# A change to a kernel

A Trainium2 kernel in Tile for eight cores. Each change is traced through the code before it is run; then its result is given, and at the end why.

## The inputs

From the reference program:

~~~python
D_MODEL = 1024
BATCH = 1
SEQ = 256
DEPTH = 1
DEC_BATCH = 1
DEC_SEQ = 256
PAST_LEN = 128
N_META = 16
GRID_W = 64
CONV_WIDTH = 512
CONV_GROUPS = 8
CONV_KERNEL = 3
N_HEADS = 8
N_KV_HEADS = 2
Q_PER_KV = N_HEADS // N_KV_HEADS
HEAD_DIM = 64
AXIS_DIM = HEAD_DIM // 2
ROPE_THETA = 10000.0
Q_BLOCK = 128
ATTN_WIDTH = N_HEADS * HEAD_DIM
KV_WIDTH = N_KV_HEADS * HEAD_DIM
MIX_WIDTH = CONV_WIDTH + ATTN_WIDTH
IN_WIDTH = 3 * CONV_WIDTH + ATTN_WIDTH + 2 * KV_WIDTH
IN_SPLITS = [CONV_WIDTH, 2 * CONV_WIDTH, 3 * CONV_WIDTH,
             3 * CONV_WIDTH + ATTN_WIDTH, 3 * CONV_WIDTH + ATTN_WIDTH + KV_WIDTH]
PEER_HEADS = 8
PEER_NKEYS = 128
PEER_EXPERTS = PEER_NKEYS * PEER_NKEYS
PEER_QDIM = 256
PEER_HALF = PEER_QDIM // 2
PEER_TOPK = 16
PEER_CHUNK = 256
EPS = 1e-6
kernel_name = 'hymba_conv_gqa_peer_encoder'
_drawn_inputs = setup_float32
def setup_float32(seed: int = 0) -> dict:
    key = jax.random.key(0)
    ks = jax.random.split(key, 16)
    nrm = jax.random.normal
    f32 = jnp.float32
    return {
        'x_prompt': nrm(ks[0], (BATCH, SEQ, D_MODEL), f32),
        'x_sample': nrm(ks[1], (DEC_BATCH, DEC_SEQ, D_MODEL), f32),
        'meta_tokens': nrm(ks[2], (N_META, D_MODEL), f32),
        'norm_mix_g': 1.0 + 0.05 * nrm(ks[3], (DEPTH, D_MODEL), f32),
        'w_in': nrm(ks[4], (DEPTH, D_MODEL, IN_WIDTH), f32) * D_MODEL ** -0.5,
        'conv_w': nrm(ks[5], (DEPTH, CONV_KERNEL, CONV_WIDTH), f32) * CONV_KERNEL ** -0.5,
        'q_norm_g': 1.0 + 0.05 * nrm(ks[6], (DEPTH, HEAD_DIM), f32),
        'k_norm_g': 1.0 + 0.05 * nrm(ks[7], (DEPTH, HEAD_DIM), f32),
        'conv_out_g': 1.0 + 0.05 * nrm(ks[8], (DEPTH, CONV_WIDTH), f32),
        'attn_out_g': 1.0 + 0.05 * nrm(ks[9], (DEPTH, ATTN_WIDTH), f32),
        'w_out': nrm(ks[10], (DEPTH, MIX_WIDTH, D_MODEL), f32) * MIX_WIDTH ** -0.5,
        'norm_ffn_g': 1.0 + 0.05 * nrm(ks[11], (DEPTH, D_MODEL), f32),
        'peer_wq': nrm(ks[12], (DEPTH, D_MODEL, PEER_HEADS * PEER_QDIM), f32) * D_MODEL ** -0.5,
        'peer_subkeys': nrm(ks[13], (DEPTH, PEER_HEADS, 2, PEER_NKEYS, PEER_HALF), f32) * PEER_HALF ** -0.5,
        'peer_u': nrm(ks[14], (DEPTH, PEER_EXPERTS, D_MODEL), f32) * D_MODEL ** -0.5,
        'peer_v': nrm(ks[15], (DEPTH, PEER_EXPERTS, D_MODEL), f32) * 0.25,
    }
def setup_float32(seed=0):
    import zlib
    import numpy as np
    out = dict(_drawn_inputs(seed))
    spreads = {}
    factors = {}
    for name, (base, spread) in spreads.items():
        noise = np.random.default_rng([zlib.crc32(name.encode()), seed]).standard_normal(out[name].shape)
        drawn = base * np.exp(spread * noise) if base else spread * noise
        out[name] = __import__('jax').numpy.asarray(drawn.astype(out[name].dtype))
    for name, factor in factors.items():
        out[name] = (out[name] * factor).astype(out[name].dtype)
    return out
def setup_inputs():
    return {k: jnp.asarray(v).astype(jnp.bfloat16) for k, v in setup_float32(0).items()}
~~~

## The kernel

This version passes the check below. Parts that the changes do not touch are left out, as marked.

~~~python
import math
import numpy as np
import ml_dtypes
import concourse.bass as bass
import concourse.tile as tile
from concourse import mybir
from concourse.kernels.custom_comms.mesh import (
    tile_mesh_allgather_device,
    tile_mesh_alltoall_device,
    tile_mesh_reducescatter_device,
)
AF = mybir.ActivationFunctionType
OP = mybir.AluOpType
AX = mybir.AxisListType
BF = mybir.dt.bfloat16
F32 = mybir.dt.float32
EPS = 1e-6
ALL = ("core_a", "core_b", "hbm")
GROUPS = [list(range(8))]
def input_shard_spec():
    return {
        "conv_w": (None, None, ALL),
        "conv_out_g": (None, ALL),
        "attn_out_g": (None, ALL),
        "w_out": (None, None, ALL),
        "norm_ffn_g": (None, ALL),
        "peer_wq": (None, None, ALL),
        "peer_subkeys": (None, ALL, None, None, None),
        "peer_u": (None, ALL, None),
        "peer_v": (None, ALL, None),
    }
# ... lines 32 to 44 stand in the diff
    t = np.arange(256)
    ang = np.zeros((64, 256))
# ... lines 47 to 61 stand in the diff
    ident_np, consts_np = _tables()
    ident_d = nc.inline_tensor(ident_np, name="ident_table")
    consts_d = nc.inline_tensor(consts_np, name="mix_consts")
    pid = nc.sync.partition_id()
    x_in = [ins["x_prompt"], ins["x_sample"]]
    w_in = ins["w_in"]
    pools = []
    def open_pool(cm):
        p = cm.__enter__()
        pools.append(cm)
        return p
    sb = open_pool(tc.sbuf_pool(name="sb", bufs=1))
    pre_cm = tc.sbuf_pool(name="pre", bufs=1)
    pre = pre_cm.__enter__()
    pst_cm = tc.sbuf_pool(name="prestream", bufs=2)
    pst = pst_cm.__enter__()
    ident = sb.tile([128, 128], BF, name="ident")
    nc.sync.dma_start(out=ident[:], in_=ident_d[:, :])
    ident = ident[:]
    gin = pre.tile([128, 8], BF, name="gin")
    nc.gpsimd.dma_start(out=gin[:], in_=ins["norm_mix_g"][0, :].rearrange("(k p) -> p k", p=128), allow_slow_non_contiguous=True)
    xraw = pre.tile([128, 4, 1024], BF, name="xraw")
    for i in range(4):
        s, h = divmod(i, 2)
        nc.sync.dma_start(out=xraw[:, i, :], in_=x_in[s][0, h * 128 : (h + 1) * 128, :])
    xmeta = pre.tile([16, 1024], BF, name="xmeta")
    nc.gpsimd.dma_start(out=xmeta[:], in_=ins["meta_tokens"][:, :])
    wsb = pre.tile([128, 8, 3, 2, 64], BF, name="wsb")
    wv = w_in[0].rearrange("(k p) n -> p k n", p=128)
    kvi = pid // 4
    starts = [[512 + pid * 64, 1536 + pid * 64], [1024 + pid * 64, 2048 + kvi * 64], [pid * 64, 2176 + kvi * 64]]
# ... lines 93 to 120 stand in the diff
    nc.sync.dma_start(out=wout[64:128], in_=wo[1])
    xs = pre.tile([128, 4, 128], BF, name="xs")
    for s in range(2):
        nc.sync.dma_start(
# ... lines 125 to 207 stand in the diff
    sq = pre.tile([128, 2, 528], BF, name="sq")
# ... lines 209 to 364 stand in the diff
    po_ = open_pool(tc.sbuf_pool(name="post", bufs=1, reuse_waits="tile"))
    st = open_pool(tc.sbuf_pool(name="poststream", bufs=2, reuse_waits="tile"))
    rt = open_pool(tc.sbuf_pool(name="route", bufs=4, reuse_waits="tile"))
# ... lines 368 to 379 stand in the diff
    Hs = po_.tile([128, 16, 512], BF, name="Hs")
    Gi = [po_.tile([128, 8, 256], BF, name=f"Gi{tt}") for tt in range(4)]
    Ss, JRs, last_exp = [], [], []
    def norms(s):
        c2 = slice(2 * s, 2 * s + 2)
# ... lines 385 to 392 stand in the diff
        psl = pw_.tile([128, 256], F32, tag="w", name="psl")
# ... lines 394 to 406 stand in the diff
            nc.vector.tensor_tensor(
                xn[:, 2 * g : 2 * g + 2, cs],
                hall[:, s, 2 * g : 2 * g + 2, 0:256],
                hrb[:, cs].unsqueeze(1).broadcast_to([128, 2, 256]),
                op=OP.mult,
            )
    def route(tt):
        S = Ss[tt]
        A = rt.tile([128, 2, 16], F32, name="A")
        S2 = rt.tile([128, 2, 128], F32, name="Sx")
        for p in range(2):
            nc.vector.max(out=A[:, p, 0:8], in_=S[:, p, :])
        for p in range(2):
            nc.vector.match_replace(out=S2[:, p, :], in_to_replace=A[:, p, 0:8], in_values=S[:, p, :], imm_value=-3.0e38)
        for p in range(2):
            nc.vector.max(out=A[:, p, 8:16], in_=S2[:, p, :])
        nA = rt.tile([128, 2], F32, name="nA")
        nc.vector.tensor_scalar(out=nA[:], in0=A[:, :, 0], scalar1=-1.0, scalar2=None, op0=OP.mult)
        Ex = rt.tile([128, 2, 128], BF, name="Ex")
        W = rt.tile([128, 2, 4], F32, name="W")
        for p in range(2):
            nc.scalar.activation(Ex[:, p, :], S[:, p, :], AF.Exp, bias=nA[:, p : p + 1])
            nc.scalar.activation(W[:, p, :], A[:, p, 0:4], AF.Exp, bias=nA[:, p : p + 1])
        C = rt.tile([128, 100], F32, name="C")
        nc.vector.tensor_tensor(
            C[:, 0:64].rearrange("p (r k) -> p r k", r=4),
            A[:, 0, 0:4].unsqueeze(2).broadcast_to([128, 4, 16]),
            A[:, 1, :].unsqueeze(1).broadcast_to([128, 4, 16]),
            op=OP.add,
        )
        nc.vector.tensor_tensor(
            C[:, 64:100].rearrange("p (k r) -> p k r", k=3),
            A[:, 1, 0:3].unsqueeze(2).broadcast_to([128, 3, 12]),
            A[:, 0, 4:16].unsqueeze(1).broadcast_to([128, 3, 12]),
            op=OP.add,
        )
        T = rt.tile([128, 16], F32, name="T")
        C2 = rt.tile([128, 100], F32, name="C2")
        nc.vector.max(out=T[:, 0:8], in_=C[:])
        nc.vector.match_replace(out=C2[:], in_to_replace=T[:, 0:8], in_values=C[:], imm_value=-3.0e38)
        nc.vector.max(out=T[:, 8:16], in_=C2[:])
        nT = rt.tile([128, 1], F32, name="nT")
        nc.vector.tensor_scalar(out=nT[:], in0=T[:, 0:1], scalar1=-1.0, scalar2=None, op0=OP.mult)
        Zt = rt.tile([128, 16], F32, name="Zt")
        Z = rt.tile([128, 1], F32, name="Z")
        last_exp.append(nc.scalar.activation(Zt[:], T[:], AF.Exp, bias=nT[:], accum_out=Z[:]))
        mx = rt.tile([128, 1], F32, name="mx")
        nc.vector.tensor_reduce(out=mx[:], in_=A[:].rearrange("p a k -> p (a k)"), axis=AX.X, op=OP.max, apply_absolute_value=True)
        th = rt.tile([128, 1], F32, name="th")
        nc.vector.scalar_tensor_tensor(out=th[:], in0=mx[:], scalar=-float(2.0**-21), in1=T[:, 15:16], op0=OP.mult, op1=OP.add)
        tau = rt.tile([128, 2, 4], F32, name="tau")
        nc.vector.tensor_scalar(out=tau[:], in0=A[:, :, 0:4], scalar1=th[:], scalar2=-1.0, op0=OP.subtract, op1=OP.mult)
        E1x = rt.tile([128, 128], BF, name="E1x")
        nc.vector.scalar_tensor_tensor(out=E1x[:], in0=S[:, 0, :], scalar=A[:, 0, 3:4], in1=Ex[:, 0, :], op0=OP.is_lt, op1=OP.mult)
        nc.vector.reciprocal(Z[:], Z[:])
        Wz = rt.tile([128, 2, 4], F32, name="Wz")
        nc.vector.tensor_scalar(out=Wz[:], in0=W[:], scalar1=Z[:], scalar2=None, op0=OP.mult)
        JI = rt.tile([128, NROW, 2, 128], BF, name="JI")
        for r in range(4):
            eng = nc.gpsimd if r < 3 else nc.vector
            eng.tensor_scalar(out=JI[:, r, 1, :], in0=S[:, 0, :], scalar1=A[:, 0, r : r + 1], scalar2=Wz[:, 0, r : r + 1], op0=OP.is_equal, op1=OP.mult)
        for r in range(3):
            eng = nc.gpsimd if r < 2 else nc.vector
            eng.tensor_scalar(out=JI[:, 4 + r, 0, :], in0=S[:, 1, :], scalar1=A[:, 1, r : r + 1], scalar2=Wz[:, 1, r : r + 1], op0=OP.is_equal, op1=OP.mult)
        for r in range(4):
            nc.vector.scalar_tensor_tensor(out=JI[:, r, 0, :], in0=S[:, 1, :], scalar=tau[:, 0, r : r + 1], in1=Ex[:, 1, :], op0=OP.is_ge, op1=OP.mult)
        for r in range(3):
            nc.vector.scalar_tensor_tensor(out=JI[:, 4 + r, 1, :], in0=S[:, 0, :], scalar=tau[:, 1, r : r + 1], in1=E1x[:], op0=OP.is_ge, op1=OP.mult)
        JR = st.tile([8 * NROW, 16, 256], BF, name="JR")
        tile_mesh_alltoall_device(
            tc, JR[:], JI[:].rearrange("p r a n -> p r (a n)"), "R (S t) r c -> S (R r) t c", replica_groups=GROUPS, stream=f"ji{tt % 2}"
        )
        JRs.append(JR)
    def gates(tt):
        JR = JRs[tt]
        Gs = st.tile([128, 128, 16], BF, name="Gs")
        for q in range(4):
            pgt = pg.tile([128, 4, 128], F32, name="pgt")
            for l in range(4):
                t = q * 4 + l
                nc.tensor.matmul(pgt[:, l, :], lhsT=JR[:, t, 0:128], rhs=JR[:, t, 128:256], start=True, stop=True)
            dst = Gs[:, :, q * 4 : (q + 1) * 4]
            src = pgt[:].rearrange("p t i -> p i t")
            if q % 2 == 0:
                nc.vector.tensor_copy(dst, src)
            else:
                nc.scalar.copy(dst, src)
        tile_mesh_alltoall_device(
            tc, Gi[tt][:], Gs[:].rearrange("p (s i) t -> p s (i t)", s=8), "R p S f -> S p R f", replica_groups=GROUPS, stream=f"g{tt % 2}"
        )
    NRAW = 8
    def expert(e):
# ... lines 499 to 501 left out
        if e < NRAW:
            nc.scalar.copy(Hs[:, e, :], pt[:])
        else:
            g = nc.scalar.activation(Hs[:, e, :], pt[:], AF.Gelu)
            dep(g, last_exp[-1], NOSYNC, "act table order")
    def value(tt):
        ts_ = slice(tt * 128, (tt + 1) * 128)
        a = st.tile([128, 16, 8, 16], BF, name="a")
        nc.vector.tensor_tensor(
            a[:], Hs[:, :, ts_].rearrange("p e (r t) -> p e r t", r=8), Gi[tt][:].rearrange("p r (e t) -> p e r t", e=16), op=OP.mult
        )
        part = st.tile([128, 1024], BF, name="part")
        for hh in range(2):
# ... lines 515 to 519 left out
            nc.scalar.copy(part[:, hh * 512 : (hh + 1) * 512], pvt[:])
        red = st.tile([128, 128], BF, name="red")
        tile_mesh_reducescatter_device(tc, red[:], part[:], "R t (S d) -> S t d", replica_groups=GROUPS)
        nc.vector.tensor_tensor(red[:], red[:], hres[:, tt, :], op=OP.add)
        fin = st.tile([128, 8, 128], BF, name="fin")
        tile_mesh_allgather_device(tc, fin[:], red[:], "R t d -> S t R d", replica_groups=GROUPS, stream="fin")
        s, h = divmod(tt, 2)
        nc.sync.dma_start(out=outs[s][0, h * 128 : (h + 1) * 128, :], in_=fin[:].rearrange("p r d -> p (r d)"))
    with tc.manual_schedule(engines={mybir.EngineType.PE}):
# ... lines 529 to 536 left out
        vview = ins["peer_v"][0].rearrange("(e p) d -> p e d", p=128)
        for q in range(8):
            d = nc.sync.dma_start(out=vsb[:, q * 2 : (q + 1) * 2, :], in_=vview[:, q * 2 : (q + 1) * 2, :])
            dep(d, red, SYNC, "after the exchange of h")
        for tt in range(4):
            route(tt)
# ... lines 543 to 547 left out
        for e in range(0, NRAW, 2):
            g = nc.scalar.activation(Hs[:, e : e + 2, :], Hs[:, e : e + 2, :], AF.Gelu)
            dep(g, last_exp[-1], NOSYNC, "act table order")
        value(0)
        gates(3)
        for tt in range(1, 4):
            value(tt)
    for cm in reversed(pools):
        cm.__exit__(None, None, None)
~~~

## The check

Each version is built for the chip and then run in the instruction-level simulator with its race detector on. The run must end, and the outputs must be finite and agree with the reference within bounds. A version can fail by a data race, a semaphore race, a deadlock, NaN or inf, wrong values, a read of memory that it has not written, or a refusal by the build. The simulator fills memory that was never written with NaN and refuses most reads of bytes that still belong to an earlier tile. Tile gives a tile its slot at its first write; tiles of one tag take their slots in the order in which the code first writes them, while other ready work may be reordered; a deadlock over slots is found when the kernel is built. The race detector takes semaphore waits and drains, with what follows from them, as order. Queue order serves between TensorE's matmuls and transposes, except in the row-tile case below; on another engine it does not order a compute instruction's write after an earlier compute instruction's read, whatever the distance. It also counts as data races, when nothing orders them, two engines on one PSUM bank and 32-partition quadrant, reads included; two matmuls from different row tiles of one tiling mode into one bank and quadrant; and two Pool instructions in which different Q7 cores both read or both write the same 16 partitions, the cores being counted from each operand's start partition. A wait on an engine's compute instruction covers its earlier compute instructions. Most reads of SBUF or PSUM bytes last written under another tensor's name are refused, padding included.

## Change 1, to the kernel above

~~~diff
--- before.py
+++ after.py
@@ -32,13 +32,10 @@
 def _tables():
     bf = ml_dtypes.bfloat16
     ident = np.eye(128, dtype=np.float32)
-    blk = np.zeros((128, 128), np.float32)
-    blk[:64, :64] = 1.0
-    blk[64:, 64:] = 1.0
-    rot = np.zeros((128, 128), np.float32)
+    rot = np.zeros((64, 64), np.float32)
     for b in range(2):
         for i in range(16):
-            m = 64 + b * 32 + i
+            m = b * 32 + i
             rot[m + 16, m] = -1.0
             rot[m, m + 16] = 1.0
     freqs = 10000.0 ** (-np.arange(0, 32, 2, dtype=np.float64) / 32)
@@ -47,15 +44,7 @@
     for i in range(16):
         ang[i] = ang[i + 16] = (t // 64) * freqs[i]
         ang[32 + i] = ang[48 + i] = (t % 64) * freqs[i]
-    cos = np.ones((128, 528), np.float32)
-    sin = np.zeros((128, 528), np.float32)
-    for s in range(2):
-        cos[64:, s * 256 : (s + 1) * 256] = np.cos(ang)
-        sin[64:, s * 256 : (s + 1) * 256] = np.sin(ang)
-    blka = np.zeros((128, 128), np.float32)
-    blka[:64, 64:] = EPS
-    blka[64:, 64:] = 1.0
-    consts = np.concatenate([blk, blka, rot, cos, sin], axis=1).astype(bf)
+    consts = np.concatenate([np.zeros((64, 64)), rot, np.cos(ang), np.sin(ang)], axis=1).astype(bf)
     return ident.astype(bf), consts
 def kernel(tc, ins, outs):
     nc = tc.nc
@@ -93,28 +82,26 @@
     for a in (1, 0, 2):
         for b in range(2):
             nc.sync.dma_start(out=wsb[:, :, a, b, :], in_=wv[:, :, bass.ds(starts[a][b], 64)])
-    consts = pre.tile([128, 1440], BF, name="consts")
-    nc.gpsimd.dma_start(out=consts[:], in_=consts_d[:, :])
-    blk = consts[:, 0:128]
-    blka = consts[:, 128:256]
-    rotm = consts[:, 256:384]
-    cosT = consts[:, 384:912]
-    sinT = consts[:, 912:1440]
+    consts = pre.tile([128, 640], BF, name="consts")
+    nc.gpsimd.dma_start(out=consts[64:128], in_=consts_d[:, :])
+    rotm = consts[:, 0:128]
+    cosT = consts[:, 128:384]
+    sinT = consts[:, 384:640]
     small = pre.tile([128, 8], BF, name="small")
     nc.gpsimd.dma_start(out=small[64:128, 0:1], in_=ins["q_norm_g"][0, :].unsqueeze(1))
     nc.gpsimd.dma_start(out=small[64:128, 1:2], in_=ins["k_norm_g"][0, :].unsqueeze(1))
+    nc.gpsimd.dma_start(out=small[0:64, 4:7], in_=ins["conv_w"][0].rearrange("k c -> c k"), allow_slow_non_contiguous=True)
     nc.gpsimd.dma_start(out=small[0:64, 2:3], in_=ins["conv_out_g"][0, :].unsqueeze(1))
     nc.gpsimd.dma_start(out=small[64:128, 2:3], in_=ins["attn_out_g"][0, :].unsqueeze(1))
     nc.gpsimd.dma_start(out=small[:, 3:4], in_=ins["norm_ffn_g"][0, :].unsqueeze(1))
-    nc.gpsimd.dma_start(out=small[0:64, 4:7], in_=ins["conv_w"][0].rearrange("k c -> c k"), allow_slow_non_contiguous=True)
     uraw = pre.tile([128, 16, 1024], BF, name="uraw")
     uview = ins["peer_u"][0].rearrange("(e p) d -> p e d", p=128)
-    for q in range(8):
-        nc.sync.dma_start(out=uraw[:, q * 2 : (q + 1) * 2, :], in_=uview[:, q * 2 : (q + 1) * 2, :])
-    subk = pre.tile([128, 2, 128], BF, name="subk")
-    nc.sync.dma_start(out=subk[:], in_=ins["peer_subkeys"][0, 0].rearrange("p n c -> n p c"))
-    wq = pre.tile([128, 8, 256], BF, name="wq")
-    nc.sync.dma_start(out=wq[:], in_=ins["peer_wq"][0].rearrange("(k p) n -> p k n", p=128))
+    udma = []
+    def load_u(n):
+        for _ in range(n):
+            q = len(udma)
+            udma.append(nc.sync.dma_start(out=uraw[:, q * 2 : (q + 1) * 2, :], in_=uview[:, q * 2 : (q + 1) * 2, :]))
+    load_u(2)
     wout = pre.tile([128, 8, 128], BF, name="wout")
     wo = ins["w_out"][0].rearrange("(h c p) d -> h p c d", h=2, p=64)
     nc.sync.dma_start(out=wout[0:64], in_=wo[0])
@@ -125,83 +112,109 @@
             out=xs[:, 2 * s : 2 * s + 2, :],
             in_=x_in[s][0].rearrange("(t p) d -> p t d", p=128)[:, :, bass.ds(pid * 128, 128)],
         )
-    epst = sb.tile([128, 1], F32, name="epst")
-    nc.vector.memset(epst[:], EPS)
-    ones = sb.tile([128, 128], BF, name="ones")
+    load_u(2)
+    subk = pre.tile([128, 2, 128], BF, name="subk")
+    nc.sync.dma_start(out=subk[:], in_=ins["peer_subkeys"][0, 0].rearrange("p n c -> n p c"))
+    wq = pre.tile([128, 8, 256], BF, name="wq")
+    nc.sync.dma_start(out=wq[:], in_=ins["peer_wq"][0].rearrange("(k p) n -> p k n", p=128))
+    load_u(4)
+    ones = sb.tile([128, 512], BF, name="ones")
     nc.vector.memset(ones[:], 1.0)
     warm = pre.tile([128, 1], F32, name="warm")
-    nc.scalar.activation(warm[:], epst[:], AF.Sqrt)
+    nc.scalar.activation(warm[:], ones[:, 0:1], AF.Exp)
     smallf = sb.tile([128, 8], F32, name="smallf")
-    nc.vector.tensor_copy(smallf[64:128, 0:2], small[64:128, 0:2])
-    nc.vector.tensor_copy(smallf[:, 2:4], small[:, 2:4])
-    nc.vector.tensor_copy(smallf[0:64, 4:7], small[0:64, 4:7])
+    nc.gpsimd.tensor_copy(smallf[64:128, 0:2], small[64:128, 0:2])
+    nc.gpsimd.tensor_copy(smallf[0:64, 4:7], small[0:64, 4:7])
+    H = slice(64, 128)
+    L = slice(0, 64)
+    dg = pre.tile([128, 2, 128], BF, name="dg")
+    rq = pre.tile([128, 2, 128], BF, name="rq")
+    dcv = pre.tile([64, 3, 64], BF, name="dcv")
+    for b in (1, 0):
+        nc.gpsimd.tensor_scalar(out=dg[H, b, :], in0=ident[H], scalar1=smallf[H, b : b + 1], scalar2=1.0, op0=OP.mult, op1=OP.mult)
+        nc.gpsimd.tensor_scalar(out=rq[H, b, :], in0=rotm[H], scalar1=smallf[H, b : b + 1], scalar2=1.0, op0=OP.mult, op1=OP.mult)
+    for k in range(3):
+        nc.gpsimd.tensor_scalar(out=dcv[:, k, :], in0=ident[L, 0:64], scalar1=smallf[L, 4 + k : 5 + k], scalar2=1.0, op0=OP.mult, op1=OP.mult)
+    nc.gpsimd.tensor_copy(smallf[:, 2:4], small[:, 2:4])
+    vpad = pre.tile([128, 5, 128], BF, name="vpad")
+    nc.gpsimd.memset(vpad[:], 0.0)
+    ub = pre.tile([64, 2, 258], BF, name="ub")
+    nc.gpsimd.memset(ub[:], 0.0)
     uT = sb.tile([128, 16, 8, 128], BF, name="uT")
     weff = sb.tile([128, 8, 256], BF, name="weff")
     hres = sb.tile([128, 4, 128], F32, name="hres")
     vsb = sb.tile([128, 16, 1024], BF, name="vsb")
     hall = sb.tile([128, 2, 8, 264], BF, name="hall")
+    I32 = mybir.dt.int32
+    dep = lambda a, b, cls, why: tc.add_manual_dep(a.ins, b.ins.name, mybir.DependencyInfo(cls, mybir.DependencyReason.DATA), reason=why)
+    NOSYNC = mybir.DependencyClass.NoSync
+    SYNC = mybir.DependencyClass.Sync
+    def rsqrt(pool, v, n, tag):
+        y = pool.tile([128, n], F32, name=f"rs_{tag}")
+        a = pool.tile([128, n], F32, name=f"ra_{tag}")
+        nc.vector.tensor_scalar(out=y[:].bitcast(I32), in0=v.bitcast(I32), scalar1=-0.5, scalar2=1597463007.0, op0=OP.mult, op1=OP.add)
+        for _ in range(3):
+            nc.vector.scalar_tensor_tensor(out=a[:], in0=y[:], scalar=-0.5, in1=y[:], op0=OP.mult, op1=OP.mult)
+            nc.vector.tensor_tensor(a[:], a[:], v, op=OP.mult)
+            nc.vector.scalar_tensor_tensor(out=y[:], in0=a[:], scalar=1.5, in1=y[:], op0=OP.add, op1=OP.mult)
+        return y
+    ms_cm = tc.manual_schedule(engines={mybir.EngineType.PE, mybir.EngineType.Activation, mybir.EngineType.DVE})
+    ms_cm.__enter__()
     pp_cm = tc.psum_pool(name="pp", bufs=1)
     pp = pp_cm.__enter__()
     def bank(i, shape, dt=F32):
         return pp.tile(shape, dt, tag=f"b{i}", name=f"b{i}")
-    def trbank():
-        return pp.tile([128, 8, 128], BF, tag="tr", name="tr", bufs=2)
+    def trbank(shape=[128, 8, 128], dt=BF):
+        return pp.tile(shape, dt, tag="tr", name="tr", bufs=2)
+    sm = bank("s", [128, 512])
+    def warmup(n):
+        for _ in range(n):
+            wu = pp.tile([128, 512], F32, tag="u", name="wu", bufs=2)
+            nc.tensor.matmul(wu[:], lhsT=ones[:, 0:128], rhs=ones[:], start=True, stop=True)
     nu = [0]
-    def u_transposes(n):
-        for _ in range(n):
+    def u_transposes(engs, pool=None, tag="u", bufs=2):
+        for g in engs:
             e = nu[0]
-            if e >= 16:
-                return
             nu[0] += 1
-            ptu = pp.tile([128, 8, 128], BF, tag="u", name="ptu", bufs=1)
+            ptu = (pool or pp).tile([128, 8, 128], BF, tag=tag, name="ptu", bufs=bufs)
             for k in range(8):
                 nc.tensor.transpose(ptu[:, k, :], uraw[:, e, k * 128 : (k + 1) * 128], ident)
-            if e % 2 == 0:
+            if g == "v":
                 nc.vector.tensor_copy(uT[:, e], ptu[:])
             else:
                 nc.scalar.copy(uT[:, e], ptu[:])
-    H = slice(64, 128)
-    L = slice(0, 64)
+    def cols_bc(dst, r, n, out_bank, meta=None):
+        for i in range(n):
+            if i % 2 == 0:
+                nc.vector.tensor_scalar(out=dst[:, i, :], in0=ones[:, 0:128], scalar1=r[:, i : i + 1], scalar2=None, op0=OP.mult)
+            else:
+                nc.scalar.activation(dst[:, i, :], ones[:, 0:128], AF.Copy, scale=r[:, i : i + 1])
+        for i in range(n):
+            if i < 4:
+                nc.tensor.matmul(out_bank[:, i * 128 : (i + 1) * 128], lhsT=dst[:, i, :], rhs=ident, start=True, stop=True)
     xT = pre.tile([128, 8, 528], BF, name="xT")
-    ssq = pre.tile([128, 8], F32, name="ssq")
+    ssq = pre.tile([128, 5], F32, name="ssq")
     nc.vector.memset(ssq[:], 1.0)
+    warmup(4)
     for i in range(4):
         ptr = trbank()
         for k in range(8):
             nc.tensor.transpose(ptr[:, k, :], xraw[:, i, k * 128 : (k + 1) * 128], ident)
+        warmup(2)
         nc.vector.tensor_tensor(xT[:, :, i * 128 : (i + 1) * 128], ptr[:], gin[:].unsqueeze(2).broadcast_to([128, 8, 128]), op=OP.mult)
         junk = pst.tile([128, 1024], BF, name="junk")
         nc.scalar.activation(junk[:], xraw[:, i, :], AF.Square, accum_out=ssq[:, i : i + 1])
     ptr = trbank()
     for k in range(8):
         nc.tensor.transpose(ptr[:, k, 0:16], xmeta[:, k * 128 : (k + 1) * 128], ident[0:16, 0:16])
+    warmup(2)
     nc.vector.tensor_tensor(xT[:, :, 512:528], ptr[:, :, 0:16], gin[:].unsqueeze(2).broadcast_to([128, 8, 16]), op=OP.mult)
     junk = pst.tile([128, 1024], BF, name="junk")
-    nc.vector.scalar_tensor_tensor(out=junk[0:16], in0=xmeta[:], scalar=1.0, in1=xmeta[:], op0=OP.mult, op1=OP.mult, accum_out=ssq[0:16, 4:5])
-    rstd = pre.tile([128, 8], F32, name="rstd")
-    nc.scalar.activation(rstd[:], ssq[:], AF.Sqrt, bias=epst[:], scale=1.0 / 1024)
-    nc.vector.reciprocal(rstd[:], rstd[:])
-    prb = bank(3, [128, 512])
-    pmeta = bank(4, [128, 4, 16])
+    nc.scalar.activation(junk[0:16], xmeta[:], AF.Square, accum_out=ssq[0:16, 4:5])
+    nc.vector.tensor_scalar(out=ssq[:], in0=ssq[:], scalar1=1.0 / 1024, scalar2=EPS, op0=OP.mult, op1=OP.add)
+    rstd = rsqrt(pre, ssq[:], 5, "x")
+    prb = bank(2, [128, 512])
     rcols = pre.tile([128, 5, 128], BF, name="rcols")
-    for i in range(5):
-        n = 128 if i < 4 else 16
-        nc.vector.tensor_scalar(out=rcols[0:n, i, :], in0=ones[0:n, :], scalar1=rstd[0:n, i : i + 1], scalar2=None, op0=OP.mult)
-        if i < 4:
-            nc.tensor.matmul(prb[:, i * 128 : (i + 1) * 128], lhsT=rcols[:, i, :], rhs=ident, start=True, stop=True)
-        else:
-            nc.tensor.matmul(pmeta[:, 3, :], lhsT=rcols[0:16, i, :], rhs=ident[0:16, 0:16], start=True, stop=True)
-    rbc = pre.tile([128, 528], F32, name="rbc")
-    nc.scalar.copy(rbc[:, 0:512], prb[:])
-    nc.scalar.copy(rbc[:, 512:528], pmeta[:, 3, :])
-    cosq = pre.tile([128, 2, 528], BF, name="cosq")
-    sinq = pre.tile([128, 2, 528], BF, name="sinq")
-    rq = pre.tile([128, 2, 128], BF, name="rq")
-    for b in range(2):
-        sc = 0.125 if b == 0 else 1.0
-        nc.gpsimd.tensor_scalar(out=cosq[64:128, b, :], in0=cosT[64:128], scalar1=smallf[64:128, b : b + 1], scalar2=sc, op0=OP.mult, op1=OP.mult)
-        nc.gpsimd.tensor_scalar(out=sinq[64:128, b, :], in0=sinT[64:128], scalar1=sc, scalar2=None, op0=OP.mult)
-        nc.gpsimd.tensor_scalar(out=rq[64:128, b, :], in0=rotm[64:128], scalar1=smallf[64:128, b : b + 1], scalar2=None, op0=OP.mult)
     qk = pre.tile([128, 2, 528], BF, name="qk")
     gv = pre.tile([128, 528], BF, name="gv")
     dsts = [qk[:, 0], qk[:, 1], gv[:]]
@@ -209,156 +222,218 @@
     t1 = pre.tile([128, 2, 528], BF, name="t1")
     t2 = pre.tile([128, 2, 528], BF, name="t2")
     qkf = pre.tile([128, 2, 528], BF, name="qkf")
-    rsk = pre.tile([128, 528], F32, name="rsk")
-    rsq = pre.tile([128, 4], F32, name="rsq")
-    for a in (1, 0, 2):
+    rbc = pre.tile([128, 528], F32, name="rbc")
+    zps = {}
+    def zmm(a):
         zp = bank(a, [128, 512])
+        zps[a] = zp
         for k in range(8):
             lw = wsb[:, k, a].rearrange("p b c -> p (b c)")
             nc.tensor.matmul(zp[:], lhsT=lw, rhs=xT[:, k, 0:512], start=(k == 0), stop=(k == 7))
         for k in range(8):
             lw = wsb[:, k, a].rearrange("p b c -> p (b c)")
-            nc.tensor.matmul(pmeta[:, a, :], lhsT=lw, rhs=xT[:, k, 512:528], start=(k == 0), stop=(k == 7))
-        dst = dsts[a]
-        nc.vector.tensor_tensor(dst[:, 0:512], zp[:], rbc[:, 0:512], op=OP.mult)
-        nc.vector.tensor_tensor(dst[:, 512:528], pmeta[:, a, :], rbc[:, 512:528], op=OP.mult)
-    for b in (1, 0):
-        w = 528 if b == 1 else 512
-        nc.scalar.activation(sq[H, b, 0:w], qk[H, b, 0:w], AF.Square)
-        prt = bank(b, [128, 512])
-        nc.tensor.matmul(prt[:], lhsT=rq[H, b], rhs=qk[H, b, 0:512], start=True, stop=True)
-        if b == 1:
-            pss = bank(3, [128, 512])
-            pxm = bank(4, [128, 4, 16])
-            nc.tensor.matmul(pss[:], lhsT=blk[H], rhs=sq[H, b, 0:512], start=True, stop=True)
-            nc.tensor.matmul(pxm[:, 0], lhsT=blk[H], rhs=sq[H, b, 512:528], start=True, stop=True)
-            nc.tensor.matmul(pxm[:, 1], lhsT=rq[H, b], rhs=qk[H, b, 512:528], start=True, stop=True)
-            nc.scalar.activation(rsk[H, 0:512], pss[H], AF.Sqrt, bias=epst[H], scale=1.0 / 64)
-            nc.scalar.activation(rsk[H, 512:528], pxm[H, 0], AF.Sqrt, bias=epst[H], scale=1.0 / 64)
-            nc.vector.reciprocal(rsk[H], rsk[H])
-            nc.vector.tensor_tensor(t2[H, b, 512:528], pxm[H, 1], sinq[H, b, 512:528], op=OP.mult)
-        else:
-            pqs = bank(3, [128, 4])
-            for i in range(4):
-                nc.tensor.matmul(pqs[:, i : i + 1], lhsT=sq[H, 0, i * 128 : (i + 1) * 128], rhs=ones[H, 0:1], start=True, stop=True)
-            nc.scalar.activation(rsq[:], pqs[:], AF.Sqrt, bias=epst[:], scale=1.0 / 64)
-            nc.vector.reciprocal(rsq[:], rsq[:])
-        nc.vector.tensor_tensor(t1[H, b, 0:w], qk[H, b, 0:w], cosq[H, b, 0:w], op=OP.mult)
-        nc.vector.tensor_tensor(t2[H, b, 0:512], prt[H], sinq[H, b, 0:512], op=OP.mult)
-        if b == 1:
-            nc.vector.tensor_tensor(t1[H, b, 0:w], t1[H, b, 0:w], t2[H, b, 0:w], op=OP.add)
-            nc.vector.tensor_tensor(qkf[H, b, 0:w], t1[H, b, 0:w], rsk[H, 0:w], op=OP.mult)
-        else:
-            nc.vector.tensor_tensor(qkf[H, b, 0:w], t1[H, b, 0:w], t2[H, b, 0:w], op=OP.add)
-    vpad = pre.tile([128, 5, 128], BF, name="vpad")
-    nc.gpsimd.memset(vpad[:], 1.0)
-    ptr = trbank()
+            nc.tensor.matmul(sm[:, a * 16 : a * 16 + 16], lhsT=lw, rhs=xT[:, k, 512:528], start=(k == 0), stop=(k == 7))
+    def zevac(a):
+        nc.vector.tensor_tensor(dsts[a][:, 0:512], zps[a][:], rbc[:, 0:512], op=OP.mult)
+        nc.vector.tensor_tensor(dsts[a][:, 512:528], sm[:, a * 16 : a * 16 + 16], rbc[:, 512:528], op=OP.mult)
+    zmm(1)
+    cols_bc(rcols, rstd, 5, prb)
+    nc.tensor.matmul(sm[:, 48:64], lhsT=rcols[0:16, 4, :], rhs=ident[0:16, 0:16], start=True, stop=True)
+    nc.scalar.copy(rbc[:, 0:512], prb[:])
+    nc.scalar.copy(rbc[:, 512:528], sm[:, 48:64])
+    zevac(1)
+    zmm(0)
+    s2 = lambda ap: ap.rearrange("p (s t) -> p s t", s=2)
+    tb = lambda ap: ap.unsqueeze(1).broadcast_to([64, 2, 256])
+    nc.scalar.activation(sq[H, 1, :], qk[H, 1, :], AF.Square)
+    nc.vector.tensor_tensor(s2(t1[H, 1, 0:512]), s2(qk[H, 1, 0:512]), tb(cosT[H]), op=OP.mult)
+    nc.vector.tensor_tensor(s2(t2[H, 1, 0:512]), s2(qk[H, 1, 0:512]), tb(sinT[H]), op=OP.mult)
+    for i in range(5):
+        lo = i * 128 if i < 4 else 400
+        nc.tensor.matmul(sm[:, 64 + i : 65 + i], lhsT=sq[H, 1, lo : lo + 128], rhs=ones[H, 0:1], start=True, stop=True)
+    prk = bank(0 + 1, [128, 512])
+    nc.tensor.matmul(prk[:], lhsT=dg[H, 1], rhs=t1[H, 1, 0:512], start=True, stop=False)
+    nc.tensor.matmul(prk[:], lhsT=rq[H, 1], rhs=t2[H, 1, 0:512], start=False, stop=True)
+    nc.tensor.matmul(sm[:, 80:96], lhsT=dg[H, 1], rhs=qk[H, 1, 512:528], start=True, stop=True)
+    vk = pre.tile([128, 5], F32, name="vk")
+    nc.vector.tensor_scalar(out=vk[:], in0=sm[:, 64:69], scalar1=1.0 / 64, scalar2=EPS, op0=OP.mult, op1=OP.add)
+    rsk = rsqrt(pre, vk[:], 5, "k")
+    rkc = pre.tile([128, 5, 128], BF, name="rkc")
+    prs = trbank([128, 512], F32)
+    cols_bc(rkc, rsk, 5, prs)
+    nc.tensor.matmul(sm[:, 96:112], lhsT=rkc[:, 4, :], rhs=ident[:, 112:128], start=True, stop=True)
+    zevac(0)
+    zmm(2)
+    rkb = pre.tile([128, 528], F32, name="rkb")
+    nc.scalar.copy(rkb[H, 0:512], prs[H])
+    nc.scalar.copy(rkb[H, 512:528], sm[H, 96:112])
+    nc.gpsimd.tensor_tensor(s2(t1[H, 0, 0:512]), s2(qk[H, 0, 0:512]), tb(cosT[H]), op=OP.mult)
+    nc.vector.tensor_tensor(s2(t2[H, 0, 0:512]), s2(qk[H, 0, 0:512]), tb(sinT[H]), op=OP.mult)
+    nc.scalar.activation(sq[H, 0, 0:512], qk[H, 0, 0:512], AF.Square)
+    nc.vector.tensor_tensor(qkf[H, 1, 0:512], prk[H], rkb[H, 0:512], op=OP.mult)
+    nc.vector.tensor_tensor(qkf[H, 1, 512:528], sm[H, 80:96], rkb[H, 512:528], op=OP.mult)
     for i in range(4):
-        nc.tensor.transpose(ptr[:, i, :], gv[:, i * 128 : (i + 1) * 128], ident)
-    nc.tensor.transpose(ptr[0:16, 4, :], gv[:, 512:528], ident)
-    nc.scalar.copy(vpad[:, 0:4, 64:128], ptr[:, 0:4, 64:128])
-    nc.scalar.copy(vpad[0:16, 4, 64:128], ptr[0:16, 4, 64:128])
-    ymine = pre.tile([128, 512], BF, name="ymine")
-    yall = pre.tile([128, 2, 8, 256], BF, name="yall")
-    def conv():
-        ub = pre.tile([64, 2, 258], BF, name="ub")
-        nc.gpsimd.memset(ub[:], 0.0)
-        gc3 = qk[L, 0, 0:512].rearrange("p (s t) -> p s t", s=2)
-        hc3 = qk[L, 1, 0:512].rearrange("p (s t) -> p s t", s=2)
-        nc.vector.tensor_tensor(ub[:, :, 1:257], gc3, hc3, op=OP.mult)
-        for s in range(2):
-            nc.vector.tensor_tensor(ub[:, s, 0:1], qk[L, 0, 527:528], qk[L, 1, 527:528], op=OP.mult)
-        cv = pre.tile([64, 2, 256], BF, name="cv")
-        nc.vector.tensor_scalar(out=cv[:], in0=ub[:, :, 0:256], scalar1=smallf[L, 4:5], scalar2=None, op0=OP.mult)
-        nc.vector.scalar_tensor_tensor(out=cv[:], in0=ub[:, :, 1:257], scalar=smallf[L, 5:6], in1=cv[:], op0=OP.mult, op1=OP.add)
-        nc.vector.scalar_tensor_tensor(out=cv[:], in0=ub[:, :, 2:258], scalar=smallf[L, 6:7], in1=cv[:], op0=OP.mult, op1=OP.add)
-        cy = pre.tile([64, 512], BF, name="cy")
-        nc.vector.tensor_tensor(cy[:], cv[:].rearrange("p s t -> p (s t)"), gv[L, 0:512], op=OP.mult)
-        csq = pre.tile([64, 512], BF, name="csq")
-        nc.scalar.activation(csq[:], cy[:], AF.Square)
-        pcs = bank(4, [128, 512])
-        nc.tensor.matmul(pcs[:], lhsT=blk[L], rhs=csq[:], start=True, stop=True)
-        crs = pre.tile([64, 512], F32, name="crs")
-        nc.scalar.activation(crs[:], pcs[L], AF.Sqrt, bias=epst[L], scale=1.0 / 64)
-        nc.vector.reciprocal(crs[:], crs[:])
-        nc.vector.scalar_tensor_tensor(out=ymine[L], in0=cy[:], scalar=smallf[L, 2:3], in1=crs[:], op0=OP.mult, op1=OP.mult)
-    conv()
+        nc.tensor.matmul(sm[:, 112 + i : 113 + i], lhsT=sq[H, 0, i * 128 : (i + 1) * 128], rhs=ones[H, 0:1], start=True, stop=True)
+    prq = bank(0, [128, 512])
+    nc.tensor.matmul(prq[:], lhsT=dg[H, 0], rhs=t1[H, 0, 0:512], start=True, stop=False)
+    nc.tensor.matmul(prq[:], lhsT=rq[H, 0], rhs=t2[H, 0, 0:512], start=False, stop=True)
+    vq = pre.tile([128, 4], F32, name="vq")
+    nc.vector.tensor_scalar(out=vq[:], in0=sm[:, 112:116], scalar1=64.0 * EPS, scalar2=None, op0=OP.add)
+    rsq = rsqrt(pre, vq[:], 4, "q")
+    nc.scalar.copy(qkf[H, 0, 0:512], prq[H])
+    zevac(2)
+    nc.gpsimd.tensor_tensor(ub[:, :, 1:257], s2(qk[L, 0, 0:512]), s2(qk[L, 1, 0:512]), op=OP.mult)
     for s in range(2):
-        pT = pre.tile([128, 3, 256], BF, name=f"pT{s}")
-        ppt = pp.tile([128, 3, 256], BF, tag="tr", name="ppt", bufs=2)
+        nc.gpsimd.tensor_tensor(ub[:, s, 0:1], qk[L, 0, 527:528], qk[L, 1, 527:528], op=OP.mult)
+    def scores_att(i):
+        s = i // 2
+        psc = bank(i % 2, [128, 272])
+        nc.tensor.matmul(psc[:, 0:256], lhsT=qkf[H, 0, i * 128 : (i + 1) * 128], rhs=qkf[H, 1, s * 256 : (s + 1) * 256], start=True, stop=True)
+        nc.tensor.matmul(psc[:, 256:272], lhsT=qkf[H, 0, i * 128 : (i + 1) * 128], rhs=qkf[H, 1, 512:528], start=True, stop=True)
+        return psc
+    zs = pre.tile([128, 4], F32, name="zs")
+    prb_ = [None] * 4
+    def softmax(i, psc):
+        nmax = pst.tile([128, 1], F32, name="nmax", bufs=4)
+        nc.vector.tensor_reduce(out=nmax[:], in_=psc[:], axis=AX.X, op=OP.max, negate=True)
+        nb = pst.tile([128, 1], F32, name="nb", bufs=4)
+        nc.vector.tensor_tensor(nb[:], nmax[:], rsq[:, i : i + 1], op=OP.mult)
+        pr = pst.tile([128, 272], BF, name="pr", bufs=4)
+        nc.scalar.activation(pr[:], psc[:], AF.Exp, bias=nb[:], scale=rsq[:, i : i + 1], accum_out=zs[:, i : i + 1])
+        prb_[i] = pr
+    po = bank(2, [128, 4, 128])
+    pT = pre.tile([128, 2, 3, 256], BF, name="pT")
+    def ptrans(s):
+        ppt = trbank([128, 3, 256])
         for h in range(2):
-            i = 2 * s + h
-            psc = bank(1 + h, [128, 272])
-            nc.tensor.matmul(psc[:, 0:256], lhsT=qkf[H, 0, i * 128 : (i + 1) * 128], rhs=qkf[H, 1, s * 256 : (s + 1) * 256], start=True, stop=True)
-            nc.tensor.matmul(psc[:, 256:272], lhsT=qkf[H, 0, i * 128 : (i + 1) * 128], rhs=qkf[H, 1, 512:528], start=True, stop=True)
-            nmax = pst.tile([128, 1], F32, name="nmax", bufs=4)
-            nc.vector.tensor_reduce(out=nmax[:], in_=psc[:], axis=AX.X, op=OP.max, negate=True)
-            nb = pst.tile([128, 1], F32, name="nb", bufs=4)
-            nc.vector.tensor_tensor(nb[:], nmax[:], rsq[:, i : i + 1], op=OP.mult)
-            pr = pst.tile([128, 272], BF, name="pr", bufs=4)
-            nc.scalar.activation(pr[:], psc[:], AF.Exp, bias=nb[:], scale=rsq[:, i : i + 1])
+            pr = prb_[2 * s + h]
             for j in range(2):
                 nc.tensor.transpose(ppt[:, j, h * 128 : (h + 1) * 128], pr[:, j * 128 : (j + 1) * 128], ident)
             nc.tensor.transpose(ppt[0:16, 2, h * 128 : (h + 1) * 128], pr[:, 256:272], ident)
-        nc.vector.tensor_copy(pT[:, 0:2], ppt[:, 0:2])
-        nc.vector.tensor_copy(pT[0:16, 2], ppt[0:16, 2])
-        po = bank(0 if s == 0 else 3, [128, 256])
-        nc.tensor.matmul(po[:], lhsT=vpad[:, 2 * s], rhs=pT[:, 0], start=True, stop=False)
-        nc.tensor.matmul(po[:], lhsT=vpad[:, 2 * s + 1], rhs=pT[:, 1], start=False, stop=False)
-        nc.tensor.matmul(po[:], lhsT=vpad[0:16, 4], rhs=pT[0:16, 2], start=False, stop=True)
-        osq = pst.tile([128, 256], BF, name="osq")
-        nc.scalar.activation(osq[:], po[:], AF.Square)
-        pyn = bank(1 if s == 0 else 2, [128, 256])
-        nc.tensor.matmul(pyn[:], lhsT=blka, rhs=osq[:], start=True, stop=True)
-        yrs = pst.tile([128, 256], F32, name="yrs")
-        nc.scalar.activation(yrs[H], pyn[H], AF.Sqrt, scale=1.0 / 64)
-        nc.vector.reciprocal(yrs[H], yrs[H])
+        nc.vector.tensor_copy(pT[:, s, 0:2], ppt[:, 0:2])
+        nc.scalar.copy(pT[0:16, s, 2], ppt[0:16, 2])
+    ssy = pre.tile([128, 4], F32, name="ssy")
+    ynat = pre.tile([128, 4, 128], BF, name="ynat")
+    ydg = pre.tile([128, 4, 128], BF, name="ydg")
+    vy = pre.tile([128, 4], F32, name="vy")
+    ymine = pre.tile([128, 512], BF, name="ymine")
+    yall = pre.tile([128, 2, 8, 256], BF, name="yall")
+    def attend(s):
+        c2 = slice(2 * s, 2 * s + 2)
+        for h in range(2):
+            i = 2 * s + h
+            hs = slice(h * 128, (h + 1) * 128)
+            nc.tensor.matmul(po[:, i, :], lhsT=pT[:, s, 0, hs], rhs=vpad[:, 2 * s], start=True, stop=False)
+            nc.tensor.matmul(po[:, i, :], lhsT=pT[:, s, 1, hs], rhs=vpad[:, 2 * s + 1], start=False, stop=False)
+            nc.tensor.matmul(po[:, i, :], lhsT=pT[0:16, s, 2, hs], rhs=vpad[0:16, 4], start=False, stop=True)
+        for h in range(2):
+            i = 2 * s + h
+            junk2 = pst.tile([128, 64], BF, name="junk2", bufs=4)
+            nc.scalar.activation(junk2[:], po[:, i, 64:128], AF.Square, accum_out=ssy[:, i : i + 1])
+        nc.vector.tensor_copy(ynat[:, c2, :], po[:, c2, :])
+        nc.vector.scalar_tensor_tensor(out=vy[:, c2], in0=zs[:, c2], scalar=64.0 * EPS, in1=zs[:, c2], op0=OP.mult, op1=OP.mult)
+        nc.vector.tensor_tensor(vy[:, c2], vy[:, c2], ssy[:, c2], op=OP.add)
+        ry = rsqrt(pre, vy[:, c2], 2, f"y{s}")
+        for h in range(2):
+            i = 2 * s + h
+            nc.vector.tensor_scalar(out=ydg[:, i, :], in0=ident, scalar1=ry[:, h : h + 1], scalar2=8.0, op0=OP.mult, op1=OP.mult)
+        pyt = trbank([128, 256], F32)
+        for h in range(2):
+            i = 2 * s + h
+            nc.tensor.matmul(pyt[:, h * 128 : (h + 1) * 128], lhsT=ynat[:, i, :], rhs=ydg[:, i, :], start=True, stop=True)
         cs = slice(s * 256, (s + 1) * 256)
-        nc.vector.scalar_tensor_tensor(out=ymine[H, cs], in0=po[H], scalar=smallf[H, 2:3], in1=yrs[H], op0=OP.mult, op1=OP.mult)
+        nc.scalar.activation(ymine[H, cs], pyt[H], AF.Copy, scale=smallf[H, 2:3])
         tile_mesh_allgather_device(tc, yall[:, s], ymine[:, cs], "R p f -> S p R f", replica_groups=GROUPS, stream=f"y{s}")
-    u_transposes(16)
-    ptr = trbank()
-    subT = pre.tile([128, 2, 128], BF, name="subT")
-    for p in range(2):
-        nc.tensor.transpose(ptr[:, p, :], subk[:, p, :], ident)
-    nc.vector.tensor_copy(subT[:], ptr[:, 0:2, :])
-    wqT = pre.tile([128, 2, 8, 128], BF, name="wqT")
-    for p in range(2):
+    p0 = scores_att(0)
+    p1 = scores_att(1)
+    ptv = trbank()
+    for i in range(4):
+        nc.tensor.transpose(ptv[:, i, :], gv[:, i * 128 : (i + 1) * 128], ident)
+    nc.tensor.transpose(ptv[0:16, 4, :], gv[:, 512:528], ident)
+    softmax(0, p0)
+    softmax(1, p1)
+    nc.scalar.copy(vpad[:, 0:4, 64:128], ptv[:, 0:4, 64:128])
+    nc.scalar.copy(vpad[0:16, 4, 64:128], ptv[0:16, 4, 64:128])
+    pcv = trbank([128, 512], F32)
+    for k in range(3):
+        nc.tensor.matmul(s2(pcv[0:64, :]), lhsT=dcv[:, k, :], rhs=ub[:, :, k : k + 256], start=(k == 0), stop=(k == 2))
+    cy = pre.tile([64, 512], BF, name="cy")
+    nc.vector.tensor_tensor(cy[:], pcv[0:64, :], gv[L, 0:512], op=OP.mult)
+    csq = pre.tile([64, 512], BF, name="csq")
+    ptrans(0)
+    p2 = scores_att(2)
+    p3 = scores_att(3)
+    nc.scalar.activation(csq[:], cy[:], AF.Square)
+    softmax(2, p2)
+    softmax(3, p3)
+    for i in range(4):
+        nc.tensor.matmul(sm[:, 128 + i : 129 + i], lhsT=csq[:, i * 128 : (i + 1) * 128], rhs=ones[L, 0:1], start=True, stop=True)
+    vc = pre.tile([128, 4], F32, name="vc")
+    nc.vector.tensor_scalar(out=vc[:], in0=sm[:, 128:132], scalar1=1.0 / 64, scalar2=EPS, op0=OP.mult, op1=OP.add)
+    rc = rsqrt(pre, vc[:], 4, "c")
+    rcc = pre.tile([128, 4, 128], BF, name="rcc")
+    pcb = trbank([128, 512], F32)
+    cols_bc(rcc, rc, 4, pcb)
+    nc.vector.scalar_tensor_tensor(out=ymine[L], in0=cy[:], scalar=smallf[L, 2:3], in1=pcb[L], op0=OP.mult, op1=OP.mult)
+    attend(0)
+    u_transposes("s")
+    ptrans(1)
+    u_transposes("s")
+    attend(1)
+    u_transposes("svs")
+    def wfold():
         ptr = trbank()
-        for k in range(8):
-            nc.tensor.transpose(ptr[:, k, :], wq[:, k, p * 128 : (p + 1) * 128], ident)
-        nc.scalar.copy(wqT[:, p], ptr[:])
-    for k in range(0, 8, 2):
-        pw = pp.tile([128, 2, 256], F32, tag="tr", name="pw", bufs=2)
-        for kk in range(2):
-            for p in range(2):
-                nc.tensor.matmul(pw[:, kk, p * 128 : (p + 1) * 128], lhsT=wqT[:, p, k + kk, :], rhs=subT[:, p, :], start=True, stop=True)
-        nc.vector.tensor_copy(weff[:, k : k + 2, :], pw[:])
+        subT = pre.tile([128, 2, 128], BF, name="subT")
+        for p in range(2):
+            nc.tensor.transpose(ptr[:, p, :], subk[:, p, :], ident)
+        nc.vector.tensor_copy(subT[:], ptr[:, 0:2, :])
+        wqT = pre.tile([128, 2, 8, 128], BF, name="wqT")
+        for p in range(2):
+            ptr = trbank()
+            for k in range(8):
+                nc.tensor.transpose(ptr[:, k, :], wq[:, k, p * 128 : (p + 1) * 128], ident)
+            if p:
+                nc.scalar.copy(wqT[:, p], ptr[:])
+            else:
+                nc.vector.tensor_copy(wqT[:, p], ptr[:])
+        for k in range(0, 8, 2):
+            pw = trbank([128, 2, 256], F32)
+            for kk in range(2):
+                for p in range(2):
+                    nc.tensor.matmul(pw[:, kk, p * 128 : (p + 1) * 128], lhsT=wqT[:, p, k + kk, :], rhs=subT[:, p, :], start=True, stop=True)
+            nc.vector.tensor_copy(weff[:, k : k + 2, :], pw[:])
     hT = pre.tile([128, 512], BF, name="hT")
-    for s in range(2):
+    phs = []
+    def hslice(s):
         cs = slice(s * 256, (s + 1) * 256)
-        ph = bank(0 if s == 0 else 4, [128, 256])
+        ph = bank(s, [128, 256])
+        phs.append(ph)
+        for i in range(2):
+            nc.tensor.matmul(ph[:, i * 128 : (i + 1) * 128], lhsT=xs[:, 2 * s + i, :], rhs=ident, start=(i == 0), stop=False)
         for c in range(8):
-            nc.tensor.matmul(ph[:], lhsT=wout[:, c, :], rhs=yall[:, s, c, :], start=(c == 0), stop=False)
-        for i in range(2):
-            nc.tensor.matmul(ph[:, i * 128 : (i + 1) * 128], lhsT=xs[:, 2 * s + i, :], rhs=ident, start=False, stop=(i == 1))
+            nc.tensor.matmul(ph[:], lhsT=wout[:, c, :], rhs=yall[:, s, c, :], start=False, stop=(c == 7))
         pay = pst.tile([128, 264], BF, name="pay")
-        nc.vector.memset(pay[:, 256:264].bitcast(F32), 0.0)
         hsq = pst.tile([128, 256], BF, name="hsq")
         nc.scalar.activation(hsq[:], ph[:], AF.Square)
+        nc.vector.memset(pay[:, 256:264].bitcast(F32), 0.0)
         nc.vector.tensor_scalar(out=pay[:, 0:256], in0=ph[:], scalar1=smallf[:, 3:4], scalar2=None, op0=OP.mult)
-        pq = bank(1 + s, [128, 2])
         for i in range(2):
-            nc.tensor.matmul(pq[:, i : i + 1], lhsT=hsq[:, i * 128 : (i + 1) * 128], rhs=ones[:, 0:1], start=True, stop=True)
-        nc.vector.tensor_copy(pay[:, 256:260].bitcast(F32), pq[:])
+            nc.tensor.matmul(sm[:, 136 + 2 * s + i : 137 + 2 * s + i], lhsT=hsq[:, i * 128 : (i + 1) * 128], rhs=ones[:, 0:1], start=True, stop=True)
+        nc.vector.tensor_copy(pay[:, 256:260].bitcast(F32), sm[:, 136 + 2 * s : 138 + 2 * s])
         tile_mesh_allgather_device(
             tc, hall[:, s].bitcast(mybir.dt.uint16), pay[:].bitcast(mybir.dt.uint16), "R p f -> S p R f", replica_groups=GROUPS, stream=f"h{s}"
         )
         nc.scalar.copy(hT[:, cs], ph[:])
-    prs = bank(3, [128, 4, 128], BF)
+    hslice(0)
+    u_transposes("v")
+    hslice(1)
+    wfold()
+    u_transposes("svsvsvsvsv")
+    prs = bank(2, [128, 4, 128], BF)
     for i in range(4):
         nc.tensor.transpose(prs[:, i, :], hT[:, i * 128 : (i + 1) * 128], ident)
     nc.vector.tensor_copy(hres[:], prs[:])
+    ms_cm.__exit__(None, None, None)
     pp_cm.__exit__(None, None, None)
     pst_cm.__exit__(None, None, None)
     pre_cm.__exit__(None, None, None)
@@ -368,12 +443,9 @@
     pw_ = open_pool(tc.psum_pool(name="pw", bufs=4))
     pg = open_pool(tc.psum_pool(name="pg", bufs=2))
     pv = open_pool(tc.psum_pool(name="pv", bufs=2))
-    dep = lambda a, b, cls, why: tc.add_manual_dep(a.ins, b.ins.name, mybir.DependencyInfo(cls, mybir.DependencyReason.DATA), reason=why)
-    NOSYNC = mybir.DependencyClass.NoSync
-    SYNC = mybir.DependencyClass.Sync
     NROW = 7
     hss = po_.tile([128, 4], F32, name="hss")
-    hrs = po_.tile([128, 4], F32, name="hrs")
+    hrs = [None, None]
     hrc = po_.tile([128, 4, 128], BF, name="hrc")
     hrb = po_.tile([128, 512], BF, name="hrb")
     xn = po_.tile([128, 8, 512], BF, name="xn")
@@ -385,8 +457,8 @@
         red = nc.vector.tensor_reduce(
             out=hss[:, c2], in_=hall[:, s, :, 256:260].bitcast(F32).rearrange("p r f -> p f r"), axis=AX.X, op=OP.add
         )
-        nc.scalar.activation(hrs[:, c2], hss[:, c2], AF.Sqrt, bias=epst[:], scale=1.0 / 1024)
-        nc.vector.reciprocal(hrs[:, c2], hrs[:, c2])
+        nc.vector.tensor_scalar(out=hss[:, c2], in0=hss[:, c2], scalar1=1.0 / 1024, scalar2=EPS, op0=OP.mult, op1=OP.add)
+        hrs[s] = rsqrt(po_, hss[:, c2], 2, f"h{s}")
         return red
     def scores(tt):
         s, h = divmod(tt, 2)
@@ -394,13 +466,13 @@
         for k in range(8):
             nc.tensor.matmul(psl[:], lhsT=hall[:, s, k, h * 128 : (h + 1) * 128], rhs=weff[:, k, :], start=(k == 0), stop=(k == 7))
         S = rt.tile([128, 2, 128], F32, name="S")
-        nc.scalar.activation(S[:].rearrange("p a n -> p (a n)"), psl[:], AF.Copy, scale=hrs[:, tt : tt + 1])
+        nc.scalar.activation(S[:].rearrange("p a n -> p (a n)"), psl[:], AF.Copy, scale=hrs[s][:, h : h + 1])
         Ss.append(S)
     def normalise(s):
         cs = slice(s * 256, (s + 1) * 256)
         pb = pw_.tile([128, 256], F32, tag="w", name="pb")
         for i in range(2):
-            nc.vector.tensor_scalar(out=hrc[:, 2 * s + i, :], in0=ones[:], scalar1=hrs[:, 2 * s + i : 2 * s + i + 1], scalar2=None, op0=OP.mult)
+            nc.vector.tensor_scalar(out=hrc[:, 2 * s + i, :], in0=ones[:, 0:128], scalar1=hrs[s][:, i : i + 1], scalar2=None, op0=OP.mult)
             nc.tensor.matmul(pb[:, i * 128 : (i + 1) * 128], lhsT=hrc[:, 2 * s + i, :], rhs=ident, start=True, stop=True)
         nc.scalar.copy(hrb[:, cs], pb[:])
         for g in range(4):
~~~

### Trace

1. Hunks in order.
 - `_tables`: `rot` becomes 64x64 and `consts` becomes [64, 640].
 - Loads: `consts[64:128]`, `small`, and `uraw` in 2+2+4 pieces.
 - `epst` goes; `ones` widens to 512; `smallf`, `dg`, `rq`, `dcv`, `vpad` and `ub` are made on Pool.
 - `rsqrt` is new, on DVE. `manual_schedule` covers PE, Activation and DVE.
 - PSUM tags: `bs`, `b0`-`b2`, `tr` x2, `u` x2.
 - The z, q/k, conv, attention and `hslice` blocks are rewritten around `sm`.
 - Post part: `hrs` becomes a list of two [128,2] tiles.

2. Tables. 64+64+256+256 = 640 columns and 64 rows, so `consts[64:128]` is filled whole. `rotm` is columns 0:128, with the rotation in 64:128, as the old H rows had it. Only `[H]` is read from `rotm`, `cosT` and `sinT`. No unwritten half is touched.

3. Rotation moved across the product. Before, sin multiplied after `rq`; now `t2 = qk*sin` goes in. Does row k carry the sin of row m? `ang[i] = ang[i + 16]`, and `rot` pairs exactly m and m+16, so yes. Meta tokens have cos 1 and sin 0; `sm[:, 80:96]` from `dg` alone is right.

4. Pool work. `smallf[64:128, 0:2]` is written from partition 64 and read by `dg`/`rq` from 64; `smallf[0:64, 4:7]` is written and read from 0. So the same Q7 core makes and uses each block. `smallf[:, 2:4]` starts at 0 and covers 64-79 by core 4, so different Q7 cores read and write the same 16 partitions here; its columns are disjoint from 0:2 in both `small` and `smallf`, which only keeps the bytes apart. `ub` is memset and written from partition 0 throughout. No Pool operand is in PSUM.

5. `rsqrt`. The int32 view is converted to fp32, multiplied by -0.5, added to 1597463007 and converted back. The Trainium skill says integers are exact only below 2^24; the loss is some tens of mantissa units in a starting guess, and three Newton steps follow: a = -0.5y², a = a·v, y = (a+1.5)y. Every v is positive: `ssq` is preset to 1.0 in all five columns, so rows 16-127 of column 4 are defined. Tile names differ (`x`, `k`, `q`, `c`, `y0`, `y1`, `h0`, `h1`), so bufs=1 shares nothing.

6. PSUM space. `bs`, `b0`, `b1`, `b2` take four banks, `tr` two and `u` two: eight. Each shape is at most 2 KiB ([128,512] F32 or [128,8,128] BF).

7. Columns of `sm`: 0-47 meta z, 48-63 rstd, 64-68 k sums, 80-95 k meta, 96-111 rsk meta, 112-115 q sums, 128-131 conv, 136-139 h sums. None overlap. Does a `start=True` break an open group there? The only multi-matmul group is `zmm`'s eight on `a*16`, issued in PE order with nothing between; elsewhere bits are cleared but data stay.

8. Row tiles on `sm`: `sq[H, ...]` uses rows 64-127 and `csq` rows 0-63, both K=64. Can they be in flight together? `vq` on DVE reads `sm[:, 112:116]` after the first set; `rsq` feeds `nb`, then `pr`, then the transposes in `ptrans(0)`, which precede the `csq` matmuls on PE. Waits order them. `prk`, `prq` and the scores stay in H; `pcv` stays in L in its own slot, and its slot's former user was read by ACT first.

9. Slot order under fixed queues. `b1`: z(1), freed by `zevac(1)`, then `prk`, freed by `qkf[H, 1]`, then scores 1 and 3, then `ph` for s=1. `b0`: z(0), `prq`, scores 0 and 2, `ph` for s=0. Scores 2 needs `softmax(0)`, written earlier. `b2`: `prb`, z(2), `po`, `prs`. `tr` after the five inputs: `prs`, `ptv`, `pcv`, `ppt0`, `pcb`, `pyt0`, `ppt1`, `pyt1`, then the three `ptr` and four `pw` of `wfold`. `ppt0` needs a slot freed by ACT's `vpad` copies or by DVE's `cy`, and both are written before it; `pcb` can take the other. Every reader freeing a slot is written ahead of its next writer, so no cycle appears. `wu` has no reader but shares `u` in PE order.

10. k norms. i=4 takes tokens 400-527, so meta tokens sit on rows 112-127, and `ident[:, 112:128]` selects them. `rcols[0:16, 4, :]` with a 16x16 identity does the same for x. All rows of `rkc` are written.

11. q scale. `vq` = sum + 64·EPS, so `rsq` = 0.125/sqrt(mean+EPS); the old 0.125 in `cosq` is absorbed.

12. Attention. Is `vpad` right with zeros? `po` columns 0-63 become 0 and 64-127 the unnormalised values; `zs` comes from `accum_out`. `vy` = 64·EPS·zs² + ssy, and 8·po/sqrt(vy) equals the normed output. `ynat` as lhsT with a diagonal rhs gives [d, t]; `[H]` holds the head. `po` groups finish one column block at a time. ACT and DVE both read `po`; the accesses lie within one tensor, where same-bank pairs are serialised.

13. Conv. `ub` columns k:k+256 against diagonal `dcv` give the three taps; column 257 stays zero and column 0 holds the last meta product. Output s2(`pcv[0:64]`) is 512 fp32, one bank.

14. `hslice`. i=0 has `start=True`, clearing the whole bank's bits; i=1 with `start=False` meets clear bits and overwrites columns 128:256, as the Trainium skill's PSUM page states. The eight `wout` matmuls then add.

15. Operands. Each DVE instruction has at most one PSUM tensor, and its SBUF pairs start in one quadrant (`rkb[H]` with `prk[H]` in PSUM; `cy` with `pcb[L]` in PSUM).

16. Space. `sb` is about 81.4 KB, `pre` 112.6 KB and `prestream` 9.2 KB: about 203 KB of about 212,800 bytes.

17. Post. `hrs[s][:, h : h + 1]` and `[:, i : i + 1]` match [128,2] tiles. No printed `epst` user remains. The left-out lines of `norms`' calls cannot be checked.

18. Forecast: no fault found. The riskiest access is the shared `sm` bank, closed by the `vq` read ahead of the `csq` matmuls and by finished groups; the residual risk is the manual order of three engines.

Verdict before the run: it passes the check (chance of passing: 77 in 100).

### Result

The version passed the check.

## Why change 1 passed

A near version read memory that it had not written, or went out of bounds:

~~~text
concourse.bass_interp.WorkerFailure: Worker process crashed during simulation: 1 (exit code 1), 2 (exit code 1), 3 (exit code 1), 4 (exit code 1), 5 (exit code 1), 7 (exit code 1), 8 (exit code 1)
Worker 1 raised RuntimeError: Attempt to read data for sbuf tensor uT_173 (id: 26) accessed memory that's uninitialized
(The other workers' errors are in this exception's `raised`, and on stderr.)
~~~

From that version to this one:

~~~diff
--- before.py
+++ after.py
@@ -429,5 +429,5 @@
     hslice(1)
     wfold()
-    u_transposes("svsv")
+    u_transposes("svsvsvsvsv")
     prs = bank(2, [128, 4, 128], BF)
     for i in range(4):
~~~

The place where the near version broke is the coverage of `uT`. The kernel before the change wrote it with one call, `u_transposes(16)`, guarded by `if e >= 16:`. Now the counter `nu` advances once per letter of the strings, and both the guard and the fixed count are gone. The strings are "s", "s", "svs", "v" and "svsvsvsvsv": 1+1+3+1+10 = 16, so `e` runs 0 to 15 and `uT[:, e]` is written for the whole [128, 16, 8, 128] tile. `uraw` is loaded to match: 2+2+4 = 8 pieces of two.

The near version ended with "svsv": 1+1+3+1+4 = 10, so `uT[:, 10]` to `uT[:, 15]` had no writer. Its message says that a read of `uT_173` met uninitialized memory, which fits those six slices. The reader is likely the left-out body of `expert`. The string "svsvsvsvsv" closes exactly that gap. The rule that unwritten memory may as a rule not be read comes from the check and the message.

The bank `sm` holds too: its only multi-matmul groups, eight matmuls in each call of `zmm`, run unbroken on PE. The row-64 matmuls into columns 112 to 115 are waited for through `vq`, `rsq`, `nb` and `pr` before the row-0 `csq` matmuls.

On a chip. No chip run of this version is shown, and a pass in the simulator leaves that open.

The trace in hindsight. The count of the strings decided it: 1+1+3+1+10 = 16 matches the second dimension of `uT`, and the near version's 10 is what failed. No step of the trace gives this count or says that the old guard and the fixed 16 were removed; step 18 names the `sm` bank as the riskiest access instead. The pass settles, for the build and the simulator, the slot order of step 9, the row tiles of step 8, the Pool work of step 4 and that the space of step 16 is enough; it does not confirm the sum itself. Step 17 rests in part on left-out lines and says so.

To carry over. When a loop with a fixed count is split into several calls driven by string lengths or a shared counter, add the calls up against the dimension of the tile they must fill, since one short string leaves slices unwritten for a later reader.
